# A change to a kernel

A Trainium2 kernel in raw Bass. Each change is traced through the code before it is run; then its result is given, and at the end why.

## The inputs

From the reference program:

~~~python
D_MODEL = 2048
BATCH = 1
SEQ = 512
DEPTH = 1
HEAD_DIM = 128
N_FOX_HEADS = 8
N_NSA_HEADS = 8
N_NSA_KV_HEADS = 2
NSA_GROUP = N_NSA_HEADS // N_NSA_KV_HEADS
FOX_WIDTH = N_FOX_HEADS * HEAD_DIM
NSA_WIDTH = N_NSA_HEADS * HEAD_DIM
NSA_KV_WIDTH = N_NSA_KV_HEADS * HEAD_DIM
MIX_WIDTH = FOX_WIDTH + NSA_WIDTH
N_BRANCH = 3
CMP_BLOCK = 32
CMP_STRIDE = 16
SEL_BLOCK = 64
N_SEL = 8
WINDOW = 512
Q_BLOCK = 128
N_BUCKETS = 32
MAX_DISTANCE = 128
D_FF = -(-(8 * D_MODEL) // (3 * 256)) * 256
N_MOD = 6
IN_SPLITS = (FOX_WIDTH, FOX_WIDTH, FOX_WIDTH, N_FOX_HEADS, NSA_WIDTH,
             N_BRANCH * NSA_KV_WIDTH, N_BRANCH * NSA_KV_WIDTH, N_BRANCH * N_NSA_HEADS)
IN_WIDTH = 3 * FOX_WIDTH + N_FOX_HEADS + NSA_WIDTH + 2 * N_BRANCH * NSA_KV_WIDTH + N_BRANCH * N_NSA_HEADS
SCALE = HEAD_DIM ** -0.5
EPS = 1e-6
NEG = -1e30
FORCE = 1e6
kernel_name = 'hymba_fox_nsa_adaln_block'
_drawn_inputs = setup_inputs
def setup_inputs(seed: int = 0) -> dict:
    key = jax.random.key(seed)
    ks = jax.random.split(key, 20)
    nrm = lambda k, shape, sc: jax.random.normal(k, shape, jnp.float32) * sc
    gain = lambda k, shape: 1.0 + 0.02 * jax.random.normal(k, shape, jnp.float32)
    return {
        'x': nrm(ks[0], (BATCH, SEQ, D_MODEL), 1.0),
        'c': nrm(ks[1], (BATCH, D_MODEL), 1.0),
        'ada_w': nrm(ks[2], (DEPTH, D_MODEL, N_MOD * D_MODEL), 0.02),
        'ada_b': nrm(ks[3], (DEPTH, N_MOD * D_MODEL), 0.02),
        'norm1_gain': gain(ks[4], (DEPTH, D_MODEL)),
        'norm2_gain': gain(ks[5], (DEPTH, D_MODEL)),
        'w_in': nrm(ks[6], (DEPTH, D_MODEL, IN_WIDTH), D_MODEL ** -0.5),
        'fox_f_bias': jax.random.uniform(ks[7], (DEPTH, N_FOX_HEADS), jnp.float32, 1.0, 4.0),
        'fox_q_gain': gain(ks[8], (DEPTH, HEAD_DIM)),
        'fox_k_gain': gain(ks[9], (DEPTH, HEAD_DIM)),
        'nsa_q_gain': gain(ks[10], (DEPTH, HEAD_DIM)),
        'nsa_k_gain': gain(ks[11], (DEPTH, N_BRANCH, HEAD_DIM)),
        'nsa_cmp_pos': nrm(ks[12], (DEPTH, 2, CMP_BLOCK, HEAD_DIM), 0.1),
        'nsa_cmp_w1': nrm(ks[13], (DEPTH, 2, CMP_BLOCK * HEAD_DIM, HEAD_DIM), (CMP_BLOCK * HEAD_DIM) ** -0.5),
        'nsa_cmp_w2': nrm(ks[14], (DEPTH, 2, HEAD_DIM, HEAD_DIM), HEAD_DIM ** -0.5),
        'rel_bias': nrm(ks[15], (N_BUCKETS, N_NSA_HEADS), 0.1),
        'mix_out_gain': gain(ks[16], (DEPTH, MIX_WIDTH)),
        'w_out': nrm(ks[17], (DEPTH, MIX_WIDTH, D_MODEL), MIX_WIDTH ** -0.5),
        'ffn_w_gate': nrm(ks[18], (DEPTH, D_MODEL, D_FF), D_MODEL ** -0.5),
        'ffn_w_up': nrm(jax.random.fold_in(ks[18], 1), (DEPTH, D_MODEL, D_FF), D_MODEL ** -0.5),
        'ffn_w_down': nrm(ks[19], (DEPTH, D_FF, D_MODEL), D_FF ** -0.5),
    }
def setup_inputs(seed=0):
    import zlib
    import numpy as np
    out = dict(_drawn_inputs(seed))
    spreads = {}
    factors = {'norm1_gain': 7.249,
     'norm2_gain': 4.745,
     'fox_q_gain': 8.0,
     'fox_k_gain': 8.0,
     'nsa_q_gain': 8.0,
     'nsa_k_gain': 8.0,
     'rel_bias': 6.188,
     'mix_out_gain': 5.473}
    for name, (base, spread) in spreads.items():
        noise = np.random.default_rng([zlib.crc32(name.encode()), seed]).standard_normal(out[name].shape)
        drawn = base * np.exp(spread * noise) if base else spread * noise
        out[name] = jnp.asarray(drawn.astype(out[name].dtype))
    for name, factor in factors.items():
        out[name] = (out[name] * factor).astype(out[name].dtype)
    return out
~~~

## The kernel

This version passes the check below. Parts that the changes do not touch are left out, as marked.

~~~python
from contextlib import ExitStack
import numpy as np
import concourse.bass as bass
from concourse import mybir
F32 = mybir.dt.float32
F32R = mybir.dt.float32r
BF16 = mybir.dt.bfloat16
ALU = mybir.AluOpType
ACT = mybir.ActivationFunctionType
AX = mybir.AxisListType
P = 128
S = 512
ST = S // P
D = 2048
KT = D // P
NH = 8
DFF = 5632
NBUCKET, MAXDIST = 32, 128
CB, CS = 32, 16
NCMP = (S - CB) // CS + 1
# ... lines 21 to 27 left out
CK = 2
CW = 512
NSTAGE, NW = 4, 2
GCH = KT // CK
G_OUT, G_FF = 11, 15
NFB = DFF // CW
NREV, NFWD = 640, 992
R_C, R_N1, R_N2, R_MIX, R_FQ, R_FK, R_NQ, R_NK = 0, 16, 32, 48, 64, 65, 66, 67
NPAR = 70
# ... lines 37 to 42 left out
def ada_plan():
    plan = {}
    for groups, first in ((range(0, 6), 0), (range(6, 11), ADA_STEPS // 2)):
# ... lines 46 to 50 left out
def hybrid_layer(nc, A, out):
    with ExitStack() as ctx:
        base = (nc.sbuf_base + 63) // 64 * 64
        RH, RQ = base, base + 65536
        RW = RQ + 57344
        RX = RW + 32768
        RM = RX + 32768
        def at(name, shape, dt, offset):
            return nc.alloc_sbuf_tensor_at(name, shape, dt, offset=offset)
        def sem(name):
            return ctx.enter_context(nc.semaphore(name))
        hhi = at("hhi", [P, KT, S], F32R, RH)
        hlo = at("hlo", [P, KT, S], F32R, RH + 32768)
# ... lines 64 to 73 stand in the diff
        wsmall_lo = at("wsmall_lo", [P, KT, NSMALL], F32R, RQ + 51200)
        fl = at("fl", [NSMALL, S], F32, RQ + 53248)
        fl2 = at("fl2", [NSMALL, S], F32, RQ + 55296)
        acc_sq = at("acc_sq", [P, D], F32, RQ)
        fq = at("fq", [P, NH, S], F32, RQ)
        fk = at("fk", [P, NH, S], F32, RQ + 16384)
        fv = at("fv", [P, ST, 2 * CW], F32, RQ + 32768)
        nq = at("nq", [P, NH, S], F32, RQ + 16384)
# ... lines 82 to 87 left out
        ostage = at("ostage", [P, 2, ST, CW], F32, RQ + 32768)
# ... lines 89 to 101 left out
        ssn = at("ssn", [P, S], F32, RX + 2048)
# ... lines 103 to 119 left out
        par = small("par", [P, NPAR])
# ... lines 121 to 129 left out
        ones = small("ones", [P, P])
        identb = small("identb", [P, P], BF16)
        maskb = small("maskb", [P, P], BF16)
        eps = small("eps", [P, 1])
# ... lines 134 to 144 left out
        ssf = small("ssf", [P, S])
# ... lines 146 to 153 left out
        PS = ctx.enter_context(nc.psum_tensor("PS", [P, 8, S], F32))
# ... lines 155 to 168 left out
        gates_e, z_done, fexp, forget_ready, gates_ready, gates_pe, gates_nat = (sem(n) for n in (
# ... lines 170 to 172 left out
        w_hi, w_lo, w_used = sem("w_hi"), sem("w_lo"), sem("w_used")
        tile_done = sem("tile_done")
        bank_free = [sem(f"bank_free{b}") for b in range(8)]
        evac, sq_done, ss_pe, ln_done, r_done, norm_done = (sem(n) for n in (
            "evac", "sq_done", "ss_pe", "ln_done", "r_done", "norm_done"))
        ada_in = [sem(f"ada_in{b}") for b in range(3)]
        ada_acc = sem("ada_acc")
        sel_ready, ready_small = sem("sel_ready"), sem("ready_small")
        s_pe, s_max, s_exp, p_done, t_pe, t_act, t_dve, o_pe, o_sb, o_ssq, ss_acc = (sem(n) for n in (
            "scores_pe", "scores_max", "scores_exp", "probs_done", "transposed_pe", "transposed_act",
            "transposed_dve", "out_pe", "out_sb", "out_squared", "squares_summed"))
        rel_in, w1_in, unf, hid_pe, hid_exp, hid_done, kcv_pe, kc_copied, kc_sq, kc_ss, kc_r, kc_ready, vc_ready = (
            sem(n) for n in ("rel_in", "w1_in", "unfolded", "hid_pe", "hid_exp", "hid_done", "kcv_pe",
                             "kc_copied", "kc_squared", "kc_ss", "kc_r", "kc_ready", "vc_ready"))
        sc_pe, sc_sub, sc_exp, pc_done, pct_pe, pct_sb = (sem(n) for n in (
            "cmp_scores", "cmp_shifted", "cmp_exp", "cmp_probs", "cmp_transposed", "cmp_transposed_sb"))
        pv_done, ry_ln, rh_ln, kc_ln = (sem(n) for n in ("pv_done", "ry_ln", "rh_ln", "kc_ln"))
        flip_pe, flip_sb, cmpb_in = sem("flip_pe"), sem("flip_sb"), sem("cmpb_in")
        mod2_pe, mod2_done = sem("mod2_pe"), sem("mod2_done")
        y_full, y_hi, y_lo = sem("y_full"), sem("y_hi"), sem("y_lo")
        ssy_pe, ry_done = sem("ssy_pe"), sem("ry_done")
# ... lines 194 to 200 stand in the diff
        w_in_t = w_in.rearrange("(k p) n -> p k n", p=P)
        ada_t = A["ada_w"][0].rearrange("(k p) n -> k p n", p=P)
        def group_cols(g):
            if g < 4:
                return [(C_FQ + CW * g, CW)]
            if g < 6:
                return [(C_FV + CW * (g - 4), CW)]
            if g < 8:
                return [(C_NQ + CW * (g - 6), CW)]
# ... lines 210 to 215 left out
        NORMED = (0, 1, 2, 3, 6, 7, 8)
# ... lines 217 to 235 left out
        def uses(g):
            return 1 + g // 2
# ... lines 238 to 241 left out
        UF = NH
# ... lines 243 to 256 left out
        def _(sp):
# ... lines 258 to 283 left out
            def ada(a):
                if a >= 3:
                    sp.wait_ge(ada_acc, a - 2)
                comp, k, half = 2 + a // 32, a % 32 // 2, a % 2
                c0 = D * comp + 1024 * half
                sp.dma_start(ada_ring[:, a % 3, :], ada_t[k, :, c0:c0 + 1024]).then_inc(ada_in[a % 3], 16)
            def free_stage(c):
                if c >= NSTAGE:
                    sp.wait_ge(w_lo, c - NSTAGE + 1)
            def project_in(g):
# ... lines 294 to 299 stand in the diff
                            sp.dma_start(stage[:, c % NSTAGE, :, n0:n0 + n],
                                         w_in_t[:, CK * j:CK * j + CK, c0:c0 + n]).then_inc(landed[c % NSTAGE], 16)
                    else:
# ... lines 303 to 315 stand in the diff
            for h in range(NH):
                at_h = h * (NREV + NFWD)
                sp.dma_start(rel_rev[:, h, :], bass.AP(tensor=line_d.tensor, offset=at_h,
                                                       ap=[[1, P], [1, S]])).then_inc(rel_in, 16)
            sp.wait_ge(w_used, 11 * GCH)
            for h in range(NH):
                at_h = h * (NREV + NFWD) + NREV + S - 1 - (CB - 1) - CS * (NCMP - 1)
                sp.dma_start(cmp_bias[:, h, :], bass.AP(tensor=line_d.tensor, offset=at_h,
                                                        ap=[[CS, NCMP], [1, S]])).then_inc(cmpb_in, 16)
            for b in range(2):
                sp.dma_start(w1[b][:, :, :], A["nsa_cmp_w1"][0, b].rearrange("(j d) n -> d j n", d=P)).then_inc(w1_in, 16)
# ... lines 327 to 342 left out
            def columns(w, i, c):
                for j in range(GCH):
                    sp.wait_ge(w_lo, c + j - NSTAGE + 1)
                    sp.dma_start(stage[:, j % NSTAGE, :, :],
                                 w[:, CK * j:CK * j + CK, bass.ds(CW * i, CW)]).then_inc(stage_in[j % NSTAGE], 16)
            def rows_of_down(i, c):
                for j in range(GCH):
                    sp.wait_ge(w_lo, c + j - NSTAGE + 1)
                    c0 = CW * (j // 2)
                    sp.dma_start(stage[:, j % NSTAGE, :, :],
                                 down_w[:, bass.ds(4 * i + CK * (j % 2), CK), c0:c0 + CW]
                                 ).then_inc(stage_in[j % NSTAGE], 16)
            c = GCH * G_FF
            columns(gate_w, 0, c)
            with sp.Fori(0, NFB - 1) as i:
                at_i = c + GCH + 3 * GCH * i
                columns(up_w, i, at_i)
                columns(gate_w, i + 1, at_i + GCH)
                rows_of_down(i, at_i + 2 * GCH)
            last = c + GCH + 3 * GCH * (NFB - 1)
            columns(up_w, NFB - 1, last)
# ... lines 364 to 373 stand in the diff
            pe.wait_ge(consts, 1)
            pe.wait_ge(par_in, 11 * 16)
            tr(PS[:, 0, 0:NPAR], parn[:, :], ident[0:NPAR, 0:NPAR]).then_inc(par_t, 1)
            tr(PS[:, 1, 0:96], adabn[:, :], ident[0:96, 0:96]).then_inc(par_t, 1)
            tr(PS[:, 2, 0:2 * CB], cposn[:, :], ident[0:2 * CB, 0:2 * CB]).then_inc(par_t, 1)
            pe.wait_ge(x_in, 16 * ST)
# ... lines 380 to 415 left out
            def columns_tile(b, slot, kk, t, k, start, stop, rhi=None, rlo=None):
# ... lines 417 to 427 left out
            def gemm(c, first_bank, free, tile, chunks=GCH, mid=None, before=None):
                for j in range(chunks):
                    pe.wait_ge(w_lo, c + j + 1)
                    for t in range(4):
                        if j == 0:
                            pe.wait_ge(bank_free[first_bank + t], free)
                        for kk in range(CK):
                            k = CK * j + kk
                            if before is not None and t == 0:
                                before(k)
                            last = tile(first_bank + t, j % NW, kk, t, k, k == 0, k == CK * chunks - 1)
                        if j == chunks - 1 and t < 3:
                            last.then_inc(tile_done, 1)
                    last.then_inc(w_used, 1)
                    if mid is not None and j == 3:
                        mid()
# ... lines 444 to 448 left out
            def project_in(g):
                mid = (lambda: squares(g - 1)) if g - 1 in NORMED and g != 6 else None
                gemm(GCH * g, bank(g, 0), uses(g), tokens_tile if g in NATURAL else columns_tile, mid=mid)
# ... lines 452 to 494 left out
            def fox_scores(h):
                def bias(o, t, n):
                    mm(o, sel[:, h, :], cumb[:, 0:n], start=False, stop=False)
                    return mm(o[:, n - P:n], identb[:, :], maskb[:, :], start=False, stop=True)
                scores(h, lambda t: fq[:, h, P * t:P * (t + 1)], lambda n: fk[:, h, 0:n], bias)
            fox_scores(0)
            for h in range(NH):
                transposes(h)
                if h + 1 < NH:
                    fox_scores(h + 1)
# ... lines 505 to 517 stand in the diff
            pe.wait_ge(rel_in, 16 * NH)
            for h in range(NH):
                if h >= 3:
                    pe.wait_ge(flip_sb, h - 2)
                mm(PS[:, 4 + h % 3, :], flip[:, :], rel_rev[:, h, :], start=True, stop=True).then_inc(flip_pe, 1)
            pe.wait_ge(w1_in, 48)
            pe.wait_ge(unf, 2)
            for b in range(2):
                for j in range(CB):
# ... lines 527 to 530 left out
            mm(PS[:, 2, 0:2 * NCMP], w2[:, 0, :], hid[:, 0, :], start=True, stop=True).then_inc(kcv_pe, 1)
# ... lines 532 to 561 left out
            for h in range(NH):
                kv = h // 4
                for win in range(2):
                    u = UF + 2 * h + win
                    transposes(u)
                    if win == 0:
                        nsa_scores(h, 1)
                        cmp_scores(h)
                        if h >= 1:
                            pe.wait_ge(o_sb, UF + h)
                    else:
# ... lines 573 to 575 left out
                        for t in range(ST):
                            last = tr(PS[0:NCMP, 7, P * t:P * (t + 1)], probc[:, t, 0:NCMP], ident[:, :])
                        last.then_inc(pct_pe, 1)
# ... lines 579 to 591 stand in the diff
            pe.wait_ge(rh_done, 1)
            def down_tile(half):
                def tile(b, slot, kk, t, k, start, stop):
                    f = CK * half + kk
# ... lines 596 to 639 stand in the diff
            act.preload_act_table_set("natural_log_exp_and_others")
            act.wait_ge(consts, 1)
            act.wait_ge(x_in, 16 * ST)
            for t in range(ST):
                f(acc_sq[:, :], xnat[:, t, :], ACT.Square, accum_out=ssx[:, t:t + 1]).then_inc(act_s, 1)
                act.wait_ge(act_s, t + 1)
            f(rx[:, :], ssx[:, :], ACT.Ln, bias=eps[:, :], scale=1.0 / D).then_inc(act_s, 1)
            act.wait_ge(act_s, ST + 1)
            f(rx[:, :], rx[:, :], ACT.Exp, scale=-0.5).then_inc(rx_done, 1)
            act.wait_ge(par_done, 3)
            f(t16[:, :], par[:, R_C:R_C + KT], ACT.Exp, scale=-1.0).then_inc(exp_c, 1)
            for k in range(KT):
                act.wait_ge(xt_pe, k + 1)
                f(xt0[:, k, :], PS[:, k % 8, :], ACT.Copy).then_inc(xt_sb, 1)
# ... lines 654 to 666 left out
            def hi(c):
                if c // GCH == 9:
                    act.wait_ge(split_in[c % NSTAGE], 16 * (c % GCH // NSTAGE + 1))
                act.wait_ge(stage_in[c % NSTAGE], 16 * (c // NSTAGE + 1))
                if c >= NW:
                    act.wait_ge(w_used, c - NW + 1)
                f(whi[:, c % NW, :, :], stage[:, c % NSTAGE, :, :], ACT.Copy).then_inc(w_hi, 1)
            def hi_at(c, j):
                act.wait_ge(stage_in[j % NSTAGE], (c + j - j % NSTAGE) * 4 + 16)
                act.wait_ge(w_used, c + j - NW + 1)
                f(whi[:, j % NW, :, :], stage[:, j % NSTAGE, :, :], ACT.Copy).then_inc(w_hi, 1)
# ... lines 678 to 681 left out
            def norm_factors(g):
                for t in range(4):
# ... lines 684 to 686 left out
                        act.wait_ge(norm_done, n - 4)
                    b = bank(g, t)
                    f(rb[:, t, :], PS[:, b, :], ACT.Ln, bias=eps[:, :], scale=1.0 / P).then_inc(bank_free[b], 1)
# ... lines 690 to 699 stand in the diff
                act.wait_ge(h_full, k + 1)
                f(hhi[:, k, :], xt0[:, k, :], ACT.Copy).then_inc(h_hi, 1)
                if k == 3:
                    hi(0)
                    hi(1)
            act.wait_ge(small_pe, 1)
            f(fl2[:, :], PS[0:NSMALL, 6, :], ACT.Exp, scale=-1.0).then_inc(gates_e, 1)
            act.wait_ge(z_done, 1)
            f(fb[:, :], fb[:, :], ACT.Exp, scale=-1.0).then_inc(fexp, 1)
            act.wait_ge(fexp, 1)
            f(fb[:, :], fb[:, :], ACT.Ln, bias=ones[0:NH, 0:1]).then_inc(fexp, 1)
# ... lines 711 to 714 left out
            def exp_tiles(u, fox):
                for i, t in enumerate(TS):
# ... lines 717 to 719 left out
                    src = PS[:, b, c0:c0 + n] if fox else prob[:, p0:p0 + n]
                    f(prob[:, p0:p0 + n], src, ACT.Exp, bias=nmax[:, t:t + 1], scale=1.0 if fox else -1.0,
                      accum_out=psum_row[:, t:t + 1]).then_inc(s_exp, 1)
            def transposed_out(u):
                act.wait_ge(t_pe, 4 * (u + 1))
                if u >= 1:
                    act.wait_ge(pv_done, u)
                f(probT[:, 0:S], PS[:, 3, :], ACT.Copy).then_inc(t_act, 1)
            def head_out(n, dst):
                if n < UF:
                    act.wait_ge(pv_done, n + 1)
                else:
                    act.wait_ge(o_pe, n - UF + 1)
                f(dst, PS[:, 6, :], ACT.Copy)
# ... lines 734 to 742 stand in the diff
            for h in range(NH):
# ... lines 744 to 751 stand in the diff
                act.wait_ge(flip_pe, h + 1)
                f(rel[:, h, :], PS[:, 4 + h % 3, :], ACT.Copy).then_inc(flip_sb, 1)
            for b in range(2):
                act.wait_ge(hid_pe, b + 1)
                f(hid2[:, b, :], PS[:, b, 0:2 * NCMP], ACT.Exp, scale=-1.0).then_inc(hid_exp, 1)
            act.wait_ge(kcv_pe, 3)
            act.wait_ge(kc_copied, 1)
            f(hid2[:, 0, :], PS[:, 2, 0:2 * NCMP], ACT.Square).then_inc(kc_sq, 1)
            act.wait_ge(kc_ss, 1)
# ... lines 761 to 766 stand in the diff
                    u = UF + 2 * h + win
                    transposed_out(u)
                    if win == 0:
                        exp_tiles(u + 1, False)
                        act.wait_ge(sc_sub, h + 1)
                        f(probc[:, :, 0:NCMP], probc[:, :, 0:NCMP], ACT.Exp).then_inc(sc_exp, 1)
                    else:
                        if h + 1 < NH:
# ... lines 775 to 789 stand in the diff
                    act.wait_ge(bank_free[bank(g, t)], uses(g + 2))
# ... lines 791 to 798 stand in the diff
            c = GCH * G_FF
            hi(c)
            hi(c + 1)
            square_x1(G_FF - 1)
            act.wait_ge(ssh_pe, 1)
            f(ssf[:, :], PS[:, 0, :], ACT.Ln, bias=eps[:, :], scale=1.0 / D).then_inc(rh_ln, 1)
            act.wait_ge(rh_ln, 1)
            f(ssf[:, :], ssf[:, :], ACT.Exp, scale=-0.5).then_inc(rh_done, 1)
# ... lines 807 to 812 stand in the diff
                    f(silu_g[:, t, :], PS[:, 4 + t, :], ACT.Silu).then_inc(bank_free[4 + t], 1)
            def high_of_g(i):
# ... lines 815 to 822 stand in the diff
                for j in range(2, 3 * GCH + 2):
                    hi_at(at_i, j)
                    if j == GCH + 2:
                        high_of_g(i)
                    if j == 2 * GCH + 1:
                        silu_tiles(3 * (G_FF + 2) + 18 * i, at_i + 2 * GCH)
            n = NFB - 1
            at_n = c + GCH + 3 * GCH * n
            for j in range(2, 2 * GCH):
                hi(at_n + j)
# ... lines 833 to 843 stand in the diff
            own = [0]
            def then(ins):
                own[0] += 1
# ... lines 847 to 849 left out
            v.tensor_copy(par[:, :], PS[:, 0, 0:NPAR]).then_inc(par_done, 1)
            v.tensor_copy(adab[:, :], PS[:, 1, 0:96]).then_inc(par_done, 1)
            v.tensor_copy(cpos[:, :], PS[:, 2, 0:2 * CB]).then_inc(par_done, 1)
# ... lines 853 to 892 left out
            def lo(c):
                dve.wait_ge(w_hi, c + 1)
                v.tensor_tensor(wlo[:, c % NW, :, :], stage[:, c % NSTAGE, :, :], whi[:, c % NW, :, :].bitcast(F32),
                                ALU.subtract).then_inc(w_lo, 1)
# ... lines 897 to 900 left out
            def ada(a):
                k, half = a % 32 // 2, a % 2
                part = acc[:, a // 32 % 2, 1024 * half:1024 * (half + 1)]
                dve.wait_ge(ada_in[a % 3], 16 * (a // 3 + 1))
                src = ada_ring[:, a % 3, :]
                if k == 0:
                    v.tensor_scalar(part, src, silu_c[:, 0:1], None, ALU.mult).then_inc(ada_acc, 1)
                else:
                    dve.wait_ge(ada_acc, a - 1)
                    v.scalar_tensor_tensor(out=part, in0=src, scalar=silu_c[:, k:k + 1], in1=part,
                                           op0=ALU.mult, op1=ALU.add).then_inc(ada_acc, 1)
            def tiles_out(g):
                for t in range(4):
                    await_tile(dve, g, t)
                    if g in NORMED:
                        v.tensor_scalar(tile_of(g, t), PS[:, bank(g, t), :], gain_of(g, t), None,
                                        ALU.mult).then_inc(evac, 1)
                    else:
                        v.tensor_copy(tile_of(g, t), PS[:, bank(g, t), :]).then_inc(bank_free[bank(g, t)], 1)
            def normalise(g):
# ... lines 921 to 926 stand in the diff
                    for a in plan[g, j]:
                        ada(a)
                    if g not in (0, 6) and j == 1:
                        tiles_out(g - 1)
                    if g - 1 in NORMED and j == 6:
                        normalise(g - 1)
            lo(0)
            for a in plan[0, 0]:
                ada(a)
# ... lines 936 to 940 left out
            dve.sem_inc(bank_free[6], 1)
# ... lines 942 to 968 left out
            def score_tile(u, i, h):
# ... lines 970 to 973 left out
                src = PS[:, b, c0:c0 + n]
                if u < UF:
                    v.tensor_reduce(nmax[:, t:t + 1], src, AX.X, ALU.max, negate=True).then_inc(s_max, 1)
                else:
                    p0 = P_SB[t]
                    v.tensor_tensor_reduce(out=prob[:, p0:p0 + n], in0=src, in1=rel[:, h, P * (3 - t):S],
                                           scale=-1.0, scalar=3e38, op0=ALU.add, op1=ALU.min,
# ... lines 981 to 1004 left out
            def sum_squares(n, dst):
                dve.wait_ge(o_sb, n + 1)
                if n % NH == 0:
                    v.tensor_copy(dst[:, :], o_sq[:, :]).then_inc(ss_acc, 1)
                else:
                    dve.wait_ge(ss_acc, n)
                    v.tensor_tensor(dst[:, :], dst[:, :], o_sq[:, :], ALU.add).then_inc(ss_acc, 1)
# ... lines 1012 to 1014 left out
            v.tensor_copy(gate[:, :, :], PS[:, 7, 0:ST * NSMALL].rearrange("p (t n) -> p t n", t=ST)).then_inc(gates_nat, 1)
            modulation(1, 2)
            dve.sem_inc(mod2_done, 1)
            for h in range(NH):
                transposed_out(h)
                if h + 1 < NH:
# ... lines 1021 to 1028 stand in the diff
                for j in range(CB):
                    for kv in range(2):
                        src = nk[:, 4 + 2 * b + kv, j:j + CS * (NCMP - 1) + 1:CS]
                        last = v.tensor_scalar(unfold[:, b, j, NCMP * kv:NCMP * (kv + 1)], src,
                                               cpos[:, CB * b + j:CB * b + j + 1], None, ALU.add)
                last.then_inc(unf, 1)
            for b in range(2):
# ... lines 1036 to 1038 left out
                v.tensor_tensor(hid[:, b, :], hid2[:, b, :], PS[:, b, 0:2 * NCMP], ALU.mult).then_inc(hid_done, 1)
            dve.wait_ge(kcv_pe, 1)
            kcs = PS[:, 2, 0:2 * NCMP].rearrange("p (h c) -> p h c", h=2)
            v.tensor_scalar(kc[:, :, 0:NCMP], kcs, par[:, R_NK:R_NK + 1], None, ALU.mult).then_inc(kc_copied, 1)
            dve.wait_ge(kc_r, 1)
            v.tensor_tensor(kc[:, :, 0:NCMP], kc[:, :, 0:NCMP], hid2[:, 1, :].rearrange("p (h c) -> p h c", h=2),
                            ALU.mult).then_inc(kc_ready, 1)
# ... lines 1046 to 1055 left out
            def cmp_probs(h):
# ... lines 1057 to 1061 left out
                v.tensor_tensor(probc[:, :, 0:NCMP], s, cmax[:, :].unsqueeze(2).to_broadcast([P, ST, NCMP]),
                                ALU.subtract).then_inc(sc_sub, 1)
            def cmp_weights(h):
# ... lines 1065 to 1067 left out
                then(v.tensor_tensor(csum[:, :], csum[:, :], gate[:, :, NH + 3 * h], ALU.mult))
                then(v.tensor_tensor(csum[:, :], csum[:, :], rowok[:, :], ALU.mult))
                v.tensor_tensor(probc[:, :, 0:NCMP], probc[:, :, 0:NCMP],
                                csum[:, :].unsqueeze(2).to_broadcast([P, ST, NCMP]), ALU.mult).then_inc(pc_done, 1)
            unit_scores(UF, 0, gate_at(0, 1))
            for h in range(NH):
                for win in range(2):
                    u = UF + 2 * h + win
                    transposed_out(u)
# ... lines 1077 to 1103 stand in the diff
                    n = 4 * (g - G_OUT) + t
                    await_tile(dve, g, t)
                    v.scalar_tensor_tensor(out=xT[:, n, :], in0=PS[:, bank(g, t), :], scalar=mod[:, 2, n:n + 1],
                                           in1=xT[:, n, :], op0=ALU.mult, op1=ALU.add).then_inc(bank_free[bank(g, t)], 1)
                for n in range(4 * (g - G_OUT), 4 * (g - G_OUT) + 4):
                    dve.wait_ge(x1_sq, n + 1)
                    if n == 0:
                        v.tensor_copy(ssf[:, :], x1_sqt[:, 0, :]).then_inc(x1_acc, 1)
# ... lines 1112 to 1119 stand in the diff
            c = GCH * G_FF
            lo(c)
            lo(c + 1)
            x1_tiles(G_FF - 1)
            dve.wait_ge(rh_done, 1)
            for k in range(KT + 1):
                if k < KT:
                    if k >= 4:
                        dve.wait_ge(h2_lo, k - 3)
                    v.scalar_tensor_tensor(out=h2t[:, k % 4, :], in0=xT[:, k, :], scalar=mod[:, 4, k:k + 1],
                                           in1=ssf[:, :], op0=ALU.mult, op1=ALU.mult).then_inc(h2_t, 1)
                if k >= 1:
                    dve.wait_ge(h2_hi, k)
# ... lines 1133 to 1156 stand in the diff
                    lo_at(at_i, j)
                    if j == GCH + 1:
                        silu_times_up(i, at_i)
                    if j == GCH + 3:
                        low_of_g(i)
                    if j > 2 * GCH + 2 and j % 2 == 1:
                        down_out((j - 2 * GCH - 3) // 2, 3 * (G_FF + 3) + 18 * i, at_i + 2 * GCH)
            n = NFB - 1
            at_n = c + GCH + 3 * GCH * n
            for j in range(2, GCH):
# ... lines 1167 to 1179 stand in the diff
            done = [0]
            def then(ins):
                done[0] += 1
# ... lines 1183 to 1235 left out
~~~

## The check

Each version is built for the chip and then run in the instruction-level simulator with its race detector on. The run must end, and the outputs must be finite and agree with the reference within bounds. A version can fail by a data race, a semaphore race, a deadlock, NaN or inf, wrong values, a read of memory that it has not written, or a refusal by the build. The simulator fills memory that was never written with NaN and refuses most reads of bytes that still belong to an earlier tile.

## Change 1, to the kernel above

~~~diff
--- before.py
+++ after.py
@@ -64,10 +64,10 @@
         ada_first = [at(f"ada_first{b}", [P, 2 * D], F32, RH + 16384 * b) for b in range(3)]
         onehot = at("onehot", [NBUCKET + 1, NREV + NFWD], F32, RH + 49152)
         line = at("line", [NH, NREV + NFWD], F32, RH + 49152 + 6656)
-        cmp_bias = at("cmp_bias", [NCMP, NH, S], F32, RH)
+        cmp_bias = at("cmp_bias", [NCMP, NH, S], F32, RH + 49152)
         rel = at("rel", [P, NH, S], F32, RH + 16384)
         rel_rev = at("rel_rev", [P, NH, S], F32, RW)
-        w1 = [at(f"w1_{b}", [P, CB, P], F32, RH + 32768 + 16384 * b) for b in range(2)]
+        w1 = [at(f"w1_{b}", [P, CB, P], F32, RH + 32768 * b) for b in range(2)]
         xt0 = at("xt0", [P, KT, S], F32, RQ)
         acc_first = at("acc_first", [P, 2 * D], F32, RQ + 32768)
         wsmall_hi = at("wsmall_hi", [P, KT, NSMALL], F32R, RQ + 49152)
@@ -194,7 +194,7 @@
         xT_in, x1_sq, x1_acc = sem("xT_in"), sem("x1_sq"), sem("x1_acc")
         ssh_pe, rh_done, h2_t, h2_hi, h2_lo = sem("ssh_pe"), sem("rh_done"), sem("h2_t"), sem("h2_hi"), sem("h2_lo")
         g_hi, g_lo, pool_s = sem("g_hi"), sem("g_lo"), sem("pool_self")
-        fin_pe, fin_sb = sem("fin_pe"), sem("fin_sb")
+        fin_pe, fin_sb, fin_last = sem("fin_pe"), sem("fin_sb"), sem("fin_last")
         out_sent = [sem(f"out_sent{b}") for b in range(2)]
         plan = ada_plan()
         w_in, w_o = A["w_in"][0], A["w_out"][0]
@@ -294,6 +294,10 @@
                 for j in range(GCH):
                     c = GCH * g + j
                     free_stage(c)
+                    if g == 6 and j == NSTAGE:
+                        sp.wait_ge(pv_done, UF)
+                        for a in range(plan[g, 0][0], plan[g, NSTAGE][0]):
+                            ada(a)
                     pieces = group_cols(g)
                     if len(pieces) == 2:
                         for (c0, n), n0, landed in zip(pieces, (0, 256), (split_in, stage_in)):
@@ -303,13 +307,10 @@
                         c0, n = pieces[0]
                         sp.dma_start(stage[:, c % NSTAGE, :, :],
                                      w_in_t[:, CK * j:CK * j + CK, c0:c0 + n]).then_inc(stage_in[c % NSTAGE], 16)
-                    for a in plan[g, j]:
-                        ada(a)
-            for g in range(6):
-                project_in(g)
-            for g in range(6, 11):
-                if g == 6:
-                    sp.wait_ge(pv_done, UF)
+                    if g != 6 or j >= NSTAGE:
+                        for a in plan[g, j]:
+                            ada(a)
+            for g in range(11):
                 project_in(g)
             sp.wait_ge(line_out, 16)
             sp.wait_ge(w_lo, 11 * GCH)
@@ -364,10 +365,17 @@
             rows_of_down(NFB - 1, last + GCH)
             out_t = out[0].rearrange("(t p) n -> p t n", p=P)
             for dg in range(4):
-                sp.wait_ge(fin_sb, 4 * (dg + 1))
-                sp.dma_start(out_t[:, :, CW * dg:CW * (dg + 1)], ostage[:, dg % 2, :, :]).then_inc(out_sent[dg % 2], 16)
+                for t in range(ST):
+                    if dg < 3:
+                        sp.wait_ge(fin_sb, 4 * dg + t + 1)
+                    elif t % 2 == 0:
+                        sp.wait_ge(fin_sb, 12 + t // 2 + 1)
+                    else:
+                        sp.wait_ge(fin_last, t // 2 + 1)
+                    sp.dma_start(out_t[:, t, CW * dg:CW * (dg + 1)], ostage[:, dg % 2, t, :]
+                                 ).then_inc(out_sent[dg % 2], 16)
             for b in range(2):
-                sp.wait_ge(out_sent[b], 32)
+                sp.wait_ge(out_sent[b], 2 * 16 * ST)
         @block.tensor
         def _(pe):
             mm, tr = nc.tensor.matmul, nc.tensor.transpose
@@ -505,13 +513,15 @@
                 if h >= 1:
                     pe.wait_ge(o_sb, h)
                 values(h, lambda kb, h=h: fv[:, kb, P * h:P * (h + 1)], True, True).then_inc(pv_done, 1)
-            pe.wait_ge(ss_acc, NH)
-            pe.wait_ge(gates_nat, 1)
-            pe.wait_ge(mod2_done, 1)
-            mm(PS[:, 7, :], ones[:, :], ssf[:, :], start=True, stop=True).then_inc(ssy_pe, 1)
+            def fox_mean():
+                pe.wait_ge(ss_acc, NH)
+                pe.wait_ge(gates_nat, 1)
+                pe.wait_ge(mod2_done, 1)
+                mm(PS[:, 7, :], ones[:, :], ssf[:, :], start=True, stop=True).then_inc(ssy_pe, 1)
+            gemm(GCH * 6, 0, uses(6), columns_tile, mid=fox_mean)
             pe.wait_ge(o_sb, NH)
             pe.wait_ge(ry_done, 1)
-            for g in range(6, 11):
+            for g in range(7, 11):
                 project_in(g)
             for b in range(8):
                 pe.wait_ge(bank_free[b], uses(12 - b // 4))
@@ -579,13 +589,16 @@
                     values(u, lambda kb, c0=2 * P * win + P * kv: nv[:, kb, c0:c0 + P], win == 0, False).then_inc(pv_done, 1)
                 pe.wait_ge(pct_sb, h + 1)
                 mm(PS[:, 6, :], vc[:, kv, :], probcT[:, :], start=False, stop=True).then_inc(o_pe, 1)
-            pe.wait_ge(ss_acc, 2 * NH)
-            mm(PS[:, 7, :], ones[:, :], ssn[:, :], start=True, stop=True).then_inc(ssy_pe, 1)
+            def nsa_mean():
+                pe.wait_ge(ss_acc, 2 * NH)
+                mm(PS[:, 0, :], ones[:, :], ssn[:, :], start=True, stop=True).then_inc(ssy_pe, 1)
             pe.wait_ge(o_sb, 2 * NH)
-            pe.wait_ge(ry_done, 2)
             for g in range(G_OUT, G_FF):
+                if g == G_OUT + 1:
+                    pe.wait_ge(ry_done, 2)
                 gemm(GCH * g, bank(g, 0), uses(g), columns_tile,
-                     before=(lambda k: pe.wait_ge(y_lo, k + 1)) if g == G_OUT else None)
+                     before=(lambda k: pe.wait_ge(y_lo, k + 1)) if g == G_OUT else None,
+                     mid=nsa_mean if g == G_OUT else None)
             pe.wait_ge(x1_acc, KT)
             pe.wait_ge(bank_free[0], uses(16))
             mm(PS[:, 0, :], ones[:, :], ssf[:, :], start=True, stop=True).then_inc(ssh_pe, 1)
@@ -596,44 +609,55 @@
                     return columns_tile(b, slot, kk, t, k, half == 0 and kk == 0, half == 1 and kk == 1,
                                         ghi[:, f, :], glo[:, f, :])
                 return tile
-            def down_blocks(c, used, lots):
-                pe.wait_ge(g_lo, lots)
-                for dg in range(4):
-                    first = 4 * (dg % 2)
-                    for half in range(2):
-                        j = 2 * dg + half
-                        pe.wait_ge(w_lo, c + j + 1)
-                        for t in range(4):
-                            if half == 0:
-                                pe.wait_ge(bank_free[first + t], used[dg % 2] + dg // 2)
-                            for kk in range(CK):
-                                last = down_tile(half)(first + t, j % NW, kk, t, 0, None, None)
-                            if half == 1 and t < 3:
-                                last.then_inc(tile_done, 1)
-                        last.then_inc(w_used, 1)
+            def down_group(c, dg, first, used, lots=None, mid=None):
+                for half in range(2):
+                    j = 2 * dg + half
+                    pe.wait_ge(w_lo, c + j + 1)
+                    for t in range(4):
+                        if half == 0:
+                            pe.wait_ge(bank_free[first + t], used)
+                        for kk in range(CK):
+                            if lots is not None and t == 0:
+                                pe.wait_ge(g_lo, lots + CK * half + kk + 1)
+                            last = down_tile(half)(first + t, j % NW, kk, t, 0, None, None)
+                        if half == 1 and t < 3:
+                            last.then_inc(tile_done, 1)
+                    last.then_inc(w_used, 1)
+                    if half == 0 and mid is not None:
+                        mid()
             c = GCH * G_FF
             gemm(c, 4, uses(15), columns_tile, before=lambda k: pe.wait_ge(h2_lo, k + 1))
             with pe.Fori(0, NFB - 1) as i:
                 at_i = c + GCH + 3 * GCH * i
                 gemm(at_i, 0, uses(16) + 3 * i, columns_tile)
                 gemm(at_i + GCH, 4, uses(15) + 1 + 3 * i, columns_tile)
-                down_blocks(at_i + 2 * GCH, (uses(16) + 1 + 3 * i, uses(15) + 2 + 3 * i), 4 * i + 4)
+                for dg in range(4):
+                    used = (uses(16) + 1 + 3 * i, uses(15) + 2 + 3 * i)[dg % 2] + dg // 2
+                    down_group(at_i + 2 * GCH, dg, 4 * (dg % 2), used, 4 * i if dg == 0 else None)
             n = NFB - 1
             last_c = c + GCH + 3 * GCH * n
             gemm(last_c, 0, uses(16) + 3 * n, columns_tile)
-            down_blocks(last_c + GCH, (uses(16) + 1 + 3 * n, uses(15) + 1 + 3 * n), 4 * n + 4)
-            for dg in range(4):
+            def by_token(dg, first):
                 for t in range(4):
-                    pe.wait_ge(bank_free[t], uses(16) + 3 * n + 3)
-                    if dg >= 1:
-                        pe.wait_ge(bank_free[4 + t], uses(15) + 3 * n + 3)
+                    pe.wait_ge(bank_free[(0, 4, 0, 0)[dg] + t], final[dg])
                 for t in range(ST):
-                    b = 4 * (dg % 2) + t
-                    if dg >= 2:
-                        pe.wait_ge(fin_sb, 4 * (dg - 2) + t + 1)
+                    b = first + t
+                    if dg == 0:
+                        pe.wait_ge(bank_free[b], final[1])
+                    if dg in (1, 2):
+                        pe.wait_ge(fin_sb, 4 * (dg - 1) + t + 1)
                     for d in range(4):
                         last = tr(PS[:, b, P * d:P * (d + 1)], xT[:, 4 * dg + d, P * t:P * (t + 1)], ident[:, :])
                     last.then_inc(fin_pe, 1)
+            used0, used1 = uses(16) + 1 + 3 * n, uses(15) + 1 + 3 * n
+            final = (used0 + 1, used1 + 1, used0 + 2, used0 + 3)
+            down_group(last_c + GCH, 0, 0, used0, 4 * n)
+            down_group(last_c + GCH, 1, 4, used1)
+            down_group(last_c + GCH, 2, 0, used0 + 1)
+            by_token(0, 4)
+            down_group(last_c + GCH, 3, 0, used0 + 2, mid=lambda: by_token(1, 4))
+            by_token(2, 4)
+            by_token(3, 0)
         @block.scalar
         def _(act):
             f = nc.scalar.activation
@@ -690,10 +714,12 @@
                     act.wait_ge(bank_free[b], uses(g + 2))
                     f(rb[:, t, :], rb[:, t, :], ACT.Exp, scale=-0.5).then_inc(r_done, 1)
             def project_in(g):
-                for j in range(GCH):
+                for j in range(2 if g == 6 else 0, GCH):
                     hi(GCH * g + j)
                     if g - 1 in NORMED and j == 1:
                         square_tiles(g - 1)
+                    if g == 6 and j == 5:
+                        mean_factor(1, 7, ssf, NH * P)
                     if g - 1 in NORMED and j == 5:
                         norm_factors(g - 1)
             for k in range(KT):
@@ -734,9 +760,9 @@
                 if n >= 1:
                     act.wait_ge(ss_acc, n)
                 f(o_sq[:, :], PS[:, 6, :], ACT.Square).then_inc(o_sb, 1)
-            def mean_factor(n, dst, width):
+            def mean_factor(n, b, dst, width):
                 act.wait_ge(ssy_pe, n)
-                f(dst[:, :], PS[:, 7, :], ACT.Ln, bias=eps[:, :], scale=1.0 / width).then_inc(ry_ln, 1)
+                f(dst[:, :], PS[:, b, :], ACT.Ln, bias=eps[:, :], scale=1.0 / width).then_inc(ry_ln, 1)
                 act.wait_ge(ry_ln, n)
                 f(dst[:, :], dst[:, :], ACT.Exp, scale=-0.5).then_inc(ry_done, 1)
             exp_tiles(0, True)
@@ -744,8 +770,10 @@
                 transposed_out(h)
                 if h + 1 < NH:
                     exp_tiles(h + 1, True)
+                if h == NH - 2:
+                    hi(GCH * 6)
+                    hi(GCH * 6 + 1)
                 head_out(h, fq[:, h, :])
-            mean_factor(1, ssf, NH * P)
             for g in range(6, 11):
                 project_in(g)
             for h in range(NH):
@@ -761,6 +789,9 @@
             f(hid2[:, 1, :], PS[:, 2, 64:64 + 2 * NCMP], ACT.Ln, bias=eps[:, :], scale=1.0 / P).then_inc(kc_ln, 1)
             act.wait_ge(kc_ln, 1)
             f(hid2[:, 1, :], hid2[:, 1, :], ACT.Exp, scale=-0.5).then_inc(kc_r, 1)
+            def mixed_hi(k):
+                act.wait_ge(y_full, k + 1)
+                f(hhi[:, k, :], (fq if k < NH else nq)[:, k % NH, :], ACT.Copy).then_inc(y_hi, 1)
             exp_tiles(UF, False)
             for h in range(NH):
                 for win in range(2):
@@ -775,15 +806,18 @@
                             exp_tiles(u + 1, False)
                         act.wait_ge(pct_pe, h + 1)
                         f(probcT[:, :], PS[0:NCMP, 7, :], ACT.Copy).then_inc(pct_sb, 1)
-                head_out(UF + h, nq[:, h, :])
-            mean_factor(2, ssn, NH * P)
-            for k in range(KT):
-                act.wait_ge(y_full, k + 1)
-                src = fq[:, k, :] if k < NH else nq[:, k - NH, :]
-                f(hhi[:, k, :], src, ACT.Copy).then_inc(y_hi, 1)
-                if k == 1:
+                mixed_hi(h)
+                if h == NH - 2:
                     hi(GCH * G_OUT)
                     hi(GCH * G_OUT + 1)
+                head_out(UF + h, nq[:, h, :])
+            hi(GCH * G_OUT + 2)
+            hi(GCH * G_OUT + 3)
+            mean_factor(2, 0, ssn, NH * P)
+            for k in range(NH, KT):
+                mixed_hi(k)
+                if k % 2 == 1:
+                    hi(GCH * G_OUT + k // 2)
             def square_x1(g):
                 for t in range(4):
                     n = 4 * (g - G_OUT) + t
@@ -791,8 +825,8 @@
                     if n >= 2:
                         act.wait_ge(x1_acc, n - 1)
                     f(x1_sqt[:, n % 2, :], xT[:, n, :], ACT.Square).then_inc(x1_sq, 1)
-            for g in range(G_OUT, G_FF):
-                for j in range(2 if g == G_OUT else 0, GCH):
+            for g in range(G_OUT + 1, G_FF):
+                for j in range(GCH):
                     hi(GCH * g + j)
                     if g > G_OUT and j == 1:
                         square_x1(g - 1)
@@ -807,6 +841,8 @@
             for k in range(KT):
                 act.wait_ge(h2_t, k + 1)
                 f(hhi[:, k, :], h2t[:, k % 4, :], ACT.Identity, bias=mod[:, 3, k:k + 1]).then_inc(h2_hi, 1)
+                if k >= 3 and k % 2 == 1:
+                    hi(c + (k + 1) // 2)
             def silu_tiles(tiles, chunks):
                 for t in range(4):
                     await_ff(act, t, tiles, chunks)
@@ -815,8 +851,7 @@
                 for t in range(4):
                     act.wait_ge(bank_free[t], uses(16) + 3 * i + 1)
                     f(ghi[:, t, :], gfull[:, t, :], ACT.Copy).then_inc(g_hi, 1)
-            for j in range(2, GCH + 2):
-                hi(c + j)
+            hi(c + GCH + 1)
             silu_tiles(3 * G_FF, c + GCH)
             with act.Fori(0, NFB - 1) as i:
                 at_i = c + GCH + 3 * GCH * i
@@ -833,11 +868,12 @@
                 if j == GCH + 1:
                     high_of_g(n)
             for dg in range(4):
-                for t in range(ST):
+                if dg >= 2:
+                    act.wait_ge(out_sent[dg % 2], 16 * ST)
+                for t in range(ST) if dg < 3 else (0, 2):
                     act.wait_ge(fin_pe, 4 * dg + t + 1)
-                    if dg >= 2:
-                        act.wait_ge(out_sent[dg % 2], 16)
-                    f(ostage[:, dg % 2, t, :], PS[:, 4 * (dg % 2) + t, :], ACT.Copy).then_inc(fin_sb, 1)
+                    b = (4 if dg < 3 else 0) + t
+                    f(ostage[:, dg % 2, t, :], PS[:, b, :], ACT.Copy).then_inc(fin_sb, 1)
         @block.vector
         def _(dve):
             v = nc.vector
@@ -921,6 +957,16 @@
                 for t in range(4):
                     dve.wait_ge(r_done, normed_before(g) + t + 1)
                     v.tensor_tensor(tile_of(g, t), tile_of(g, t), rb[:, t, :], ALU.mult).then_inc(norm_done, 1)
+            def mixed(k, low):
+                y = (fq if k < NH else nq)[:, k % NH, :]
+                if not low:
+                    dve.wait_ge(ry_done, 1 if k < NH else 2)
+                    v.scalar_tensor_tensor(out=y, in0=y, scalar=par[:, R_MIX + k:R_MIX + k + 1],
+                                           in1=(ssf if k < NH else ssn)[:, :], op0=ALU.mult,
+                                           op1=ALU.mult).then_inc(y_full, 1)
+                else:
+                    dve.wait_ge(y_hi, k + 1)
+                    v.tensor_tensor(hlo[:, k, :], y, hhi[:, k, :].bitcast(F32), ALU.subtract).then_inc(y_lo, 1)
             def project_in(g, first=0):
                 for j in range(first, GCH):
                     lo(GCH * g + j)
@@ -1021,8 +1067,14 @@
                     unit_scores(h + 1, h + 1, lambda t: None)
                 if h >= 1:
                     sum_squares(h - 1, ssf)
+                if h == NH - 2:
+                    lo(GCH * 6)
+                    lo(GCH * 6 + 1)
             sum_squares(NH - 1, ssf)
-            for g in range(6, 11):
+            for a in (*plan[6, 0], *plan[6, 1]):
+                ada(a)
+            project_in(6, 2)
+            for g in range(7, 11):
                 project_in(g)
             tiles_out(10)
             for b in range(2):
@@ -1077,27 +1129,27 @@
                     if win == 0:
                         unit_scores(u + 1, h, gate_at(h, 2))
                         cmp_probs(h)
+                        mixed(h, False)
                         if h >= 1:
                             sum_squares(UF + h - 1, ssn)
                     else:
                         cmp_weights(h)
                         if h + 1 < NH:
                             unit_scores(u + 1, h + 1, gate_at(h + 1, 1))
-            sum_squares(2 * NH - 1, ssn)
-            for k in range(KT + 1):
-                if k < KT:
-                    dve.wait_ge(ry_done, 1 if k < NH else 2)
-                    y = fq[:, k, :] if k < NH else nq[:, k - NH, :]
-                    v.scalar_tensor_tensor(out=y, in0=y, scalar=par[:, R_MIX + k:R_MIX + k + 1],
-                                           in1=(ssf if k < NH else ssn)[:, :], op0=ALU.mult,
-                                           op1=ALU.mult).then_inc(y_full, 1)
-                if k >= 1:
-                    y = fq[:, k - 1, :] if k - 1 < NH else nq[:, k - 1 - NH, :]
-                    dve.wait_ge(y_hi, k)
-                    v.tensor_tensor(hlo[:, k - 1, :], y, hhi[:, k - 1, :].bitcast(F32), ALU.subtract).then_inc(y_lo, 1)
-                if k == 3:
+                if h == NH - 2:
                     lo(GCH * G_OUT)
                     lo(GCH * G_OUT + 1)
+                mixed(h, True)
+            sum_squares(2 * NH - 1, ssn)
+            lo(GCH * G_OUT + 2)
+            lo(GCH * G_OUT + 3)
+            for k in range(NH, KT + 1):
+                if k < KT:
+                    mixed(k, False)
+                if k > NH:
+                    mixed(k - 1, True)
+                    if k % 2 == 0:
+                        lo(GCH * G_OUT + k // 2 - 1)
             def x1_tiles(g):
                 dve.wait_ge(xT_in, 16)
                 for t in range(4):
@@ -1112,8 +1164,8 @@
                     else:
                         dve.wait_ge(x1_acc, n)
                         v.tensor_tensor(ssf[:, :], ssf[:, :], x1_sqt[:, n % 2, :], ALU.add).then_inc(x1_acc, 1)
-            for g in range(G_OUT, G_FF):
-                for j in range(2 if g == G_OUT else 0, GCH):
+            for g in range(G_OUT + 1, G_FF):
+                for j in range(GCH):
                     lo(GCH * g + j)
                     if g > G_OUT and j == 1:
                         x1_tiles(g - 1)
@@ -1133,24 +1185,25 @@
                     v.scalar_tensor_tensor(out=hlo[:, k - 1, :], in0=h2t[:, (k - 1) % 4, :], scalar=mod[:, 3, k - 1:k],
                                            in1=hhi[:, k - 1, :].bitcast(F32), op0=ALU.add,
                                            op1=ALU.subtract).then_inc(h2_lo, 1)
-            def silu_times_up(i, c):
-                for t in range(4):
+                    if k >= 4 and k % 2 == 0:
+                        lo(c + k // 2)
+            def silu_times_up(i, c, tiles=range(4)):
+                for t in tiles:
                     await_ff(dve, t, 3 * (G_FF + 1) + 18 * i, c + GCH)
                     v.tensor_tensor(gfull[:, t, :], PS[:, t, :], silu_g[:, t, :], ALU.mult).then_inc(bank_free[t], 1)
-            def low_of_g(i):
-                for t in range(4):
+            def low_of_g(i, tiles=range(4)):
+                for t in tiles:
                     dve.wait_ge(g_hi, 4 * i + t + 1)
                     v.tensor_tensor(glo[:, t, :], gfull[:, t, :], ghi[:, t, :].bitcast(F32),
                                     ALU.subtract).then_inc(g_lo, 1)
-            def down_out(dg, tiles, chunks):
+            def down_out(dg, tiles, chunks, first=None):
                 for t in range(4):
                     n = 4 * dg + t
                     await_ff(dve, t, tiles + 3 * dg, chunks + 2 * dg + 2)
-                    b = 4 * (dg % 2) + t
+                    b = (4 * (dg % 2) if first is None else first) + t
                     v.scalar_tensor_tensor(out=xT[:, n, :], in0=PS[:, b, :], scalar=mod[:, 5, n:n + 1],
                                            in1=xT[:, n, :], op0=ALU.mult, op1=ALU.add).then_inc(bank_free[b], 1)
-            for j in range(2, GCH + 2):
-                lo(c + j)
+            lo(c + GCH + 1)
             with dve.Fori(0, NFB - 1) as i:
                 at_i = c + GCH + 3 * GCH * i
                 for j in range(2, 3 * GCH + 2):
@@ -1167,13 +1220,20 @@
                 lo(at_n + j)
             lo(at_n + GCH)
             lo(at_n + GCH + 1)
-            silu_times_up(n, at_n)
-            low_of_g(n)
+            for t in range(5):
+                if t < 4:
+                    silu_times_up(n, at_n, (t,))
+                if t >= 1:
+                    low_of_g(n, (t - 1,))
             for j in range(2, GCH + 2):
                 if j < GCH:
                     lo(at_n + GCH + j)
                 if j % 2 == 1:
-                    down_out((j - 3) // 2, 3 * (G_FF + 2) + 18 * n, at_n + GCH)
+                    dg = (j - 3) // 2
+                    down_out(dg, 3 * (G_FF + 2) + 18 * n, at_n + GCH, (0, 4, 0, 0)[dg])
+            for t in (1, 3):
+                dve.wait_ge(fin_pe, 12 + t + 1)
+                v.tensor_copy(ostage[:, 1, t, :], PS[:, t, :]).then_inc(fin_last, 1)
         @block.gpsimd
         def _(pool):
             g = nc.gpsimd
~~~

### Trace

1. The diff, hunk by hunk.
 - SBUF: `cmp_bias` moves to RH+49152; `w1` moves to RH and RH+32768.
 - New semaphore `fin_last`.
 - SP `project_in`: group 6 loads four chunks before the `pv_done` wait, and its ada loads are deferred.
 - SP output: one DMA per (dg, t), waiting on `fin_sb` or `fin_last`.
 - PE: `fox_mean` is `mid` of gemm 6, `nsa_mean` is `mid` of gemm 11 in bank 0, `g_lo` waits become per-f, and the tail is reordered with `by_token`.
 - ACT: early `hi` calls, `mean_factor` takes a bank, `mixed_hi` moves into the NSA loop, and the output copies use new banks, with only t 0 and 2 for dg 3.
 - DVE: `mixed`, early `lo` calls, per-tile last silu, `down_out` bank argument, and two output copies into `ostage[:, 1, t]`.

2. SBUF moves. `hhi` rows 0..7 cover RH..RH+16384, which is `w1[0]`; `hlo` rows 0..7 cover RH+32768..RH+49152, which is `w1[1]`. `rel` at RH+16384 and `cmp_bias` at RH+49152 (8·512·4 = 16384 bytes) fill the two other quarters. Does `mixed_hi(0)` overwrite a live `w1[0]`? ACT has already passed `hid_pe` 2, so PE has read it, and DVE reaches `hlo` after `hid_exp`. Rows 8..15 are written only after the last scores have been consumed. `cmp_bias` over `line` comes after `line_out` 16. These close.

3. Group 6 start. Chunks 48..51 need `w_lo` 45..48. At h = 6 ACT does `hi(48)`, `hi(49)` (needing `w_used` 47, 48) and DVE does `lo` of both. SP at chunk 52 needs `w_lo` 49, which is there, then `pv_done` 8 from PE's last fox `values`. DVE takes the ada steps of `plan[6, 0]` and `plan[6, 1]` before `lo(50)`, and chunk 50 is already loaded. No cycle appears. Whether stage overlaps a fox buffer rests on left-out layout lines.

4. `fox_mean`. Gemm 6 writes banks 0..3; bank 3's ACT copy precedes `values(7)` through `probT`. The mid, after chunk 51, waits for `ss_acc` 8, which DVE gives before `lo(50)`. ACT calls `mean_factor` at j = 5, after `hi(53)`, whose `w_used` 52 is incremented before the mid. PE waits for `o_sb` 8 and `ry_done` 1 before banks 4..7. Closed.

5. NSA mixing. DVE sends `y_full` h+1 in win 0; ACT's `mixed_hi(h)` follows its `pct_pe` wait; DVE's low part comes last in h and waits for `y_hi` h+1. ACT's earlier wait on `s_max` is served by `unit_scores(u + 1)` ahead of that low part. At h = 6, `hi(88)` and `lo(88)` need stage loads whose SP lines are left out. After the loop, `lo(90)` and `lo(91)` depend on PE chunks 88 and 89, which need `y_lo` up to 4.

6. Second mean. The mid after chunk 91 needs `y_lo` 8 and `ss_acc` 16, both earlier on DVE. It writes bank 0 while gemm 11 owns banks 4..7, and `ry_done` 2 is awaited before gemm 12. ACT then does k = 9, 11, 13, 15 → `hi` 92..95; DVE does k = 10, 12, 14, 16 → `lo` 92..95. `hi(93)` needs `w_used` 92, fed by `lo(92)` at DVE k = 10. Counts agree.

7. Interleave of h2. ACT k = 3 gives `hi(c+2)`, k = 15 gives `hi(c+8)`, then `hi(c+9)`; DVE k = 4..16 gives `lo(c+2)..lo(c+8)`, then c+9. `hi(c+3)` at k = 5 needs PE chunk c+1, hence `h2_lo` 4, which DVE sends at k = 4 before `lo(c+2)`. Closed.

8. Down blocks. `g_lo` waits are lots+1..lots+4, matching f = 0..3. In the last block dg 0, 2, 3 use banks 0..3 at used0, used0+1, used0+2, and dg 1 uses banks 4..7. DVE's bank tuple (0, 4, 0, 0) matches, and `final` is used0+1, used1+1, used0+2, used0+3. `by_token(0, 4)` waits for bank 4+t at `final[1]`; `by_token(1)` and `by_token(2)` wait for `fin_sb` up to 4 and 8. `by_token(3, 0)` waits for dg 3's evacuation. ACT's last `hi` needs chunk 5 of the last down block, which PE finishes before `by_token(0)`. PSUM and progress hold.

9. Output stage. `ostage[:, 1]` serves dg 1 and dg 3. SP sends dg 1 with `sp.dma_start(out_t[:, t, ...], ostage[:, dg % 2, t, :]).then_inc(out_sent[dg % 2], 16)`, four DMAs, so `out_sent[1]` reaches 64 once all four reads have ended. ACT rewrites the slot at dg 3 for t = 0 and 2 after `act.wait_ge(out_sent[dg % 2], 16 * ST)`, so its two tiles are ordered.

10. DVE writes the same slot for t = 1 and 3:
 `dve.wait_ge(fin_pe, 12 + t + 1)`
 `v.tensor_copy(ostage[:, 1, t, :], PS[:, t, :])`.
 Does `fin_pe` 14 imply that the dg 1 DMA of tile 1 has read its source? `fin_pe` 14 is PE's second tile of `by_token(3, 0)`. Before it PE waited for `final[3]`, which DVE produces itself, and in `by_token(2)` for `fin_sb` 5..8. `fin_sb` 8 is ACT's dg 1 copy into `ostage`, which is what allows the DMA to be issued. It precedes the read instead of following it.

11. Other possible links: ACT's dg 2 copies wait for `out_sent[0]`, the other slot. PE has no `fin_sb` wait above 8. The only waits on `out_sent[1]` are ACT's at dg 3 and SP's at the end, and DVE waits on nothing that follows either. The Trainium skill's DMA page says completion is known only from the full semaphore increment; issue order on SP gives DVE nothing. The DMA read of `ostage[:, 1, 1, :]` and the DVE write of the same bytes are therefore unordered, and so are those for t = 3. The old code had ACT wait on `out_sent` before every reuse.

12. SP's own waits for dg 3: 13, `fin_last` 1, 14, `fin_last` 2, matching ACT's two and DVE's two increments. The end waits 2·16·4 = 128 per slot, which matches.

13. Weighing. The unordered reuse of `ostage[:, 1, 1]` and `ostage[:, 1, 3]` is shown by printed lines and has no ordering on any schedule. A stall from the unseen SP lines around group 11 is only possible. The forecast is a data race between the dg 1 output DMAs and DVE's dg 3 copies, reported by the race detector near the end of the run.

Verdict before the run: it fails with a data race (chance of passing: 6 in 100).

### Result

The version failed with a data race.

~~~text
RaceCondition: Single-core race (core 0)
WRITE(ostage_78) without proper synchronization with prior op READ(ostage_78) that updates out_sent1 to 32, but this WRITE only waited on out_sent1 >= 0. The prior op is SDMA packets on HWDGE queue of SP (qSPDynamicHW) engines 0,1,2,3,4,5,6,7,8,9,10,11,12,13,14,15 (#582 on engine 0).
Prior Instruction I-981 :  SP DMACopy wait:S[fin_sb]>=6 out=[dt.float32@out_0_set+262656:[[2048, 128], [1, 512]]] in=[dt.float32@ostage_78_set+2560:[[4096, 128], [1, 512]]] queue=qSPDynamicHW mode=Copy oob_is_err=True cce_op=AluOpType.bypass single_packet=False ant_dge_precooked=True  update:S[out_sent1]+=16
Current Instruction I-10760 : DVE TensorCopy wait:S[fin_pe]>=14 out=[dt.float32@ostage_78_set+2560:[[4096, 128], [1, 512]]] in=[dt.float32@PS_set+512:[[4096, 128], [1, 512]]]  update:S[fin_last]++1
~~~

## Trying a fix

Step 10 found this fault: the read of I-981 is the dg 1 output DMA of tile 1, issued after `fin_sb` 6, and I-10760 is DVE's copy after `fin_pe` 14, with `out_sent1` awaited at 0. The copy for t = 3 has the same slip. DVE has to await `out_sent[1]` at 64, all four dg 1 reads, before its first copy.

~~~diff
--- before.py
+++ after.py
@@ -1232,4 +1232,5 @@
                     dg = (j - 3) // 2
                     down_out(dg, 3 * (G_FF + 2) + 18 * n, at_n + GCH, (0, 4, 0, 0)[dg])
+            dve.wait_ge(out_sent[1], 16 * ST)
             for t in (1, 3):
                 dve.wait_ge(fin_pe, 12 + t + 1)
~~~

The wait at 64 covers the four dg 1 DMAs. Increments of `out_sent[1]` beyond 64 come from dg 3: the first is sent after `fin_sb` 13, which ACT gives only after its own wait at 64, so they follow the counted ones. SP issues the dg 1 DMAs on `fin_sb` 5 to 8, which need nothing of DVE's last copies, so no cycle appears. The remaining risk is a second fault hidden behind this one near the end of the run. Chance of passing: 88 in 100.

The patched version passed the check.

The run confirms that DVE's wait for 64 on `out_sent[1]` removes the reported race and that no second fault shows in the simulator; the patched version was not run on a chip. The patch cures the fault for t = 1 and t = 3, though no run tested the two apart. It also makes DVE's first copy wait for the dg 1 reads of the other tiles. The division of the last copies between ACT and DVE stays.

## Why change 1 failed

The deciding rule, from the Trainium skill's DMA page, is that only the full semaphore increment shows that a DMA has finished. In the kernel before the change, ACT alone rewrote the slots, behind an `out_sent` wait.

A chip has no such order either, so a late DMA could send dg 3 data to dg 1's columns; not run.

The trace in hindsight. The forecast was right, and by the real cause. Steps 10 and 11 decided it. Step 10 is loose where it says that `fin_sb` 8 allows tile 1's DMA and precedes its read: that DMA is released by `fin_sb` 6, and 8 is tile 3's copy. Neither count shows that a read has ended.

Step 6 is false in "`hi(93)` needs `w_used` 92, fed by `lo(92)` at DVE k = 10". The wait is 93 − 2 + 1 = 92, and the 92nd increment is chunk 91's, fed by `lo(91)` before the k loop. It is `hi(94)`, needing 93, that depends on `lo(92)`. The finding of no stall stands.

Step 3's stage layout, step 5's SP loads for group 11 and its `s_max` wait, and step 6's bank numbers for gemm 11 rest on left-out lines. The patched version, which differs from the failing one only by one wait, settles those doubts for the simulator.

To carry over. When copies into a staging slot that DMAs read are split between two engines, check that each writing engine itself waits for, or is ordered after, the DMAs' full completion count. A producer semaphore for the new data does not by itself cover the slot's previous reader.
